# A change to a kernel

A Trainium2 kernel in raw Bass. Each change is traced through the code before it is run; then its result is given, and at the end why.

## The inputs

From the reference program:

~~~python
D_MODEL = 1024
BATCH = 1
SEQ = 256
DEPTH = 2
CONV_WIDTH = D_MODEL // 2
CONV_GROUPS = 8
CONV_KERNEL = 31
N_HEADS = 8
HEAD_DIM = 64
N_KV_HEADS = 2
GQA = N_HEADS // N_KV_HEADS
ATTN_WIDTH = N_HEADS * HEAD_DIM
KV_WIDTH = N_KV_HEADS * HEAD_DIM
MIX_WIDTH = CONV_WIDTH + ATTN_WIDTH
N_BRANCH = 3
IN_WIDTH = 2 * CONV_WIDTH + ATTN_WIDTH + 6 * KV_WIDTH + N_HEADS * N_BRANCH
CMP_BLOCK = 32
CMP_STRIDE = 16
CMP_HIDDEN = 256
SEL_BLOCK = 64
SEL_TOPK = 8
WINDOW = 512
Q_BLOCK = 128
FORCE_BONUS = 1e4
NEG_INF = -1e30
D_FF = 2816
N_EXPERTS = 8
TOP_K = 2
D_FF_EXPERT = 3584
N_DENSE = (DEPTH + 1) // 2
N_MOE = DEPTH // 2
EPS = 1e-6
kernel_name = "hymba_conformer_nsa_moe_block"
_drawn_inputs = setup_inputs
def setup_inputs(seed: int = 0) -> dict:
    key = jax.random.key(seed)
    ks = jax.random.split(key, 32)
    def nrm(k, shape, scale):
        return jax.random.normal(k, shape, jnp.float32) * scale
    L, Dh = DEPTH, HEAD_DIM
    return {
        "x": nrm(ks[0], (BATCH, SEQ, D_MODEL), 1.0),
        "attn_norm_g": 1.0 + nrm(ks[1], (L, D_MODEL), 0.02),
        "w_in": nrm(ks[2], (L, D_MODEL, IN_WIDTH), D_MODEL ** -0.5),
        "conv_dw_w": nrm(ks[3], (L, CONV_KERNEL, CONV_WIDTH), CONV_KERNEL ** -0.5),
        "conv_dw_b": nrm(ks[4], (L, CONV_WIDTH), 0.02),
        "conv_ln_g": 1.0 + nrm(ks[5], (L, CONV_WIDTH), 0.02),
        "conv_ln_b": nrm(ks[6], (L, CONV_WIDTH), 0.02),
        "q_norm_g": 1.0 + nrm(ks[7], (L, Dh), 0.02),
        "k_norm_g": 1.0 + nrm(ks[8], (L, N_BRANCH, Dh), 0.02),
        "cmp_pos_k": nrm(ks[9], (L, CMP_BLOCK, Dh), 0.1),
        "cmp_pos_v": nrm(ks[10], (L, CMP_BLOCK, Dh), 0.1),
        "cmp_k_w1": nrm(ks[11], (L, CMP_BLOCK * Dh, CMP_HIDDEN), (CMP_BLOCK * Dh) ** -0.5),
        "cmp_k_b1": nrm(ks[12], (L, CMP_HIDDEN), 0.02),
        "cmp_k_w2": nrm(ks[13], (L, CMP_HIDDEN, Dh), CMP_HIDDEN ** -0.5),
        "cmp_k_b2": nrm(ks[14], (L, Dh), 0.02),
        "cmp_v_w1": nrm(ks[15], (L, CMP_BLOCK * Dh, CMP_HIDDEN), (CMP_BLOCK * Dh) ** -0.5),
        "cmp_v_b1": nrm(ks[16], (L, CMP_HIDDEN), 0.02),
        "cmp_v_w2": nrm(ks[17], (L, CMP_HIDDEN, Dh), CMP_HIDDEN ** -0.5),
        "cmp_v_b2": nrm(ks[18], (L, Dh), 0.02),
        "w_out": nrm(ks[19], (L, MIX_WIDTH, D_MODEL), MIX_WIDTH ** -0.5),
        "ffn_norm_g": 1.0 + nrm(ks[20], (L, D_MODEL), 0.02),
        "dense_w1": nrm(ks[21], (N_DENSE, D_MODEL, D_FF), D_MODEL ** -0.5),
        "dense_w3": nrm(ks[22], (N_DENSE, D_MODEL, D_FF), D_MODEL ** -0.5),
        "dense_w2": nrm(ks[23], (N_DENSE, D_FF, D_MODEL), D_FF ** -0.5),
        "router_w": nrm(ks[24], (N_MOE, D_MODEL, N_EXPERTS), D_MODEL ** -0.5),
        "moe_w1": nrm(ks[25], (N_MOE, N_EXPERTS, D_MODEL, D_FF_EXPERT), D_MODEL ** -0.5),
        "moe_w3": nrm(ks[26], (N_MOE, N_EXPERTS, D_MODEL, D_FF_EXPERT), D_MODEL ** -0.5),
        "moe_w2": nrm(ks[27], (N_MOE, N_EXPERTS, D_FF_EXPERT, D_MODEL), D_FF_EXPERT ** -0.5),
    }
def setup_inputs(seed=0):
    import zlib
    import numpy as np
    out = dict(_drawn_inputs(seed))
    spreads = {}
    factors = {'q_norm_g': 2.689,
     'k_norm_g': 4.149,
     'cmp_pos_k': 3.113,
     'cmp_k_b1': 8.0,
     'cmp_k_b2': 6.557,
     'cmp_v_b1': 2.822,
     'cmp_v_b2': 3.737}
    for name, (base, spread) in spreads.items():
        noise = np.random.default_rng([zlib.crc32(name.encode()), seed]).standard_normal(out[name].shape)
        drawn = base * np.exp(spread * noise) if base else spread * noise
        out[name] = __import__('jax').numpy.asarray(drawn.astype(out[name].dtype))
    for name, factor in factors.items():
        out[name] = (out[name] * factor).astype(out[name].dtype)
    return out
~~~

## The kernel

This version passes the check below. Parts that the changes do not touch are left out, as marked.

~~~python
from contextlib import ExitStack
import concourse.bass as bass
from concourse import mybir
P = 128
BANK = 512
ALU = mybir.AluOpType
ACT = mybir.ActivationFunctionType
F32 = mybir.dt.float32
F32R = mybir.dt.float32r
I32 = mybir.dt.int32
AX_X = mybir.AxisListType.X
NEG = -1e30
EPS = 1e-6
def hymba_trunk(nc, x, w_in, cmp_k_w1, cmp_v_w1, w_out, dense_w1, dense_w3, dense_w2,
                moe_w1, moe_w3, moe_w2, small, rows, router, out):
    S, D = x.shape
    L = w_in.shape[0]
    CONV = w_out.shape[1] // 2
    HD, KV, G = 64, 2, 4
# ... lines 20 to 22 left out
    NCMP = (S - CMP_BLOCK) // CMP_STRIDE + 1
    CPAD = 32
    MC = CPAD + NCMP
    HID = cmp_k_w1.shape[2]
# ... lines 27 to 29 left out
    KD = D // P
    NH = D // BANK
# ... lines 32 to 37 left out
    FCH = FE // BANK
# ... lines 39 to 42 left out
    col, at = {}, 0
# ... lines 44 to 48 left out
    SLOTS, SLOT, PIECE, RAW, SPLIT = 4, 8 * BANK, 4 * BANK, 7, 3
    DG = 2 * P
    NDG = FD // DG
# ... lines 52 to 63 left out
    slot_of = {key: n for n, key in enumerate(slots)}
    halved = [key for key in slots if key[0] == "win" and key[2] < 2]
    turn_of = {key: len([o for o in slots[:n + 1] if o not in halved and slot_of[o] % SLOTS == n % SLOTS])
               for n, key in enumerate(slots)}
    piece_of = {key: n for n, key in enumerate(pieces)}
    BASE = len(pieces)
# ... lines 70 to 76 stand in the diff
    HALF, QUARTER = P // 2, P // 4
    SHARED = tuple(((2, n * QUARTER, QUARTER, 0), (n, HALF, QUARTER, QUARTER), (n, 0, QUARTER, HALF),
                    (n, QUARTER, QUARTER, HALF + QUARTER)) for n in range(2))
    MIXED = (((0, 0, P, 0),), ((1, 0, HALF, 0), (2, 0, HALF, HALF)))
    PAIRED = (((0, 0, HALF, 0), (1, 0, HALF, HALF)),)
    WHOLE = (((0, 0, P, 0),), ((0, P, P, 0),))
# ... lines 83 to 129 stand in the diff
            at.append(at[-1] + n)
        return at, again
    PARTS = tally([len(order) for order in FETCH], len(FETCH_AGAIN))
    USES = tally([len(uses(lanes)) for lanes in LANES], len(uses(WHOLE)))
    STEPS = tally([FCH * len(lanes) for lanes in LANES], FCH * len(WHOLE))
    OWN, FOUR = tally([len(lanes) for lanes in LANES], len(WHOLE)), tally([4] * TURNS, 4)
    COPIED = tally([2 * len(lanes) for lanes in LANES], 2 * len(WHOLE))
    SUMS = tally([2 * BLOCKS * len(lanes) for lanes in LANES], 2 * BLOCKS * len(WHOLE))
    SELECTS = tally([NT * sum(len(readers(lane)) for lane in lanes) for lanes in LANES], NT * len(WHOLE))
    def places():
        free, got, filled = list(FIRST_PARTS), [], [0] * RING
        until = {}
        for t, lanes in enumerate(LANES):
            last = last_uses(lanes)
            for what in FETCH[t]:
                if free:
                    s, after = free.pop(0), None
# ... lines 147 to 149 left out
                until[s] = USES[0][t] + last[what]
                filled[s] += 1
# ... lines 152 to 157 stand in the diff
            return ctx.enter_context(nc.sbuf_tensor(name, shape, dt))
        def sem(name):
# ... lines 160 to 162 left out
        assert SHIFT * 4 == 64
# ... lines 164 to 173 left out
        ident = sb("ident", [P, P])
        before = sb("before", [P, P])
# ... lines 176 to 213 left out
        def carve(sizes):
            at, got = 0, []
# ... lines 216 to 252 left out
        hn_flat = hn[:].rearrange("p i d -> p (i d)")
# ... lines 254 to 261 left out
        cpT = sq_[:, 0:NT * BANK].rearrange("p (i n) -> p i n", i=NT)
# ... lines 263 to 265 left out
        hT_hi, hT_lo = sb_d("hT_hi", [P, KD, S], F32R), sb_d("hT_lo", [P, KD, S], F32R)
        dact_hi, dact_lo = sb_d("dact_hi", [P, 2, 2, S], F32R), sb_d("dact_lo", [P, 2, 2, S], F32R)
        dsg, dact = sb_d("dsg", [P, 2, 2 * S]), sb_d("dact", [P, 2, 2 * S])
        dense_phase.close()
# ... lines 270 to 277 stand in the diff
        selT = sb_e("selT", [P, 2, S])
        slot_weight = sb_e("slot_weight", [P, 2])
        key, rank, room, extra = sb_e("key", [P, E]), sb_e("rank", [P, E]), sb_e("room", [P, E]), sb_e("extra", [P, E])
        above, perm = sb_e("above", [P, E, E]), sb_e("perm", [P, E, E])
        moved = sb_e("moved", [P, NT, E, E])
# ... lines 283 to 289 stand in the diff
        glu_arrived = [sem(f"glu{h}_arrived") for h in range(2)]
        slot_arrived = [sem(f"slot{s}_arrived") for s in range(SLOTS)]
        piece_arrived = [sem(f"piece{s}_arrived") for s in range(RAW)]
        part_arrived = [sem(f"part{s}_arrived") for s in range(RING)]
# ... lines 294 to 323 left out
        w_hi_ready, w_lo_ready, w_used = sem("w_hi_ready"), sem("w_lo_ready"), sem("w_used")
# ... lines 325 to 333 left out
        sg_ready, act_ready = sem("sg_ready"), sem("act_ready")
        actT_psum, actT_ready = sem("actT_psum"), sem("actT_ready")
        sel_ready, own_psum, own_ready = sem("sel_ready"), sem("own_psum"), sem("own_ready")
        xs_psum, xs_ready = sem("xs_psum"), sem("xs_ready")
        down_psum, summed, back_psum, added = sem("down_psum"), sem("summed"), sem("back_psum"), sem("added")
# ... lines 339 to 366 left out
        def last_read(key):
            kind, l, c = key
# ... lines 369 to 373 left out
        def wait_slot(eng, kind, l, c):
            n = slot_of[kind, l, c]
            eng.wait_ge(slot_arrived[n % SLOTS], 16 * turn_of[kind, l, c])
        def wait_raw(eng, t):
            eng.wait_ge(piece_arrived[t % RAW], 16 * (t // RAW + 1))
        def part(s):
            if s < 2 * SLOTS:
                home, at = ring, s
            elif s < 2 * SLOTS + 2 * SPLIT:
                home, at = scratch, s - 2 * SLOTS
            else:
                home, at = ring_more, s - 2 * SLOTS - 2 * SPLIT
            return home[:, at * PIECE:(at + 1) * PIECE]
        def nth(j, counts, n):
            at, again = counts
            return at[j] + n if isinstance(j, int) else j * again + (at[TURNS] + n)
        def used(j, lanes, key):
            return nth(j, USES, BASE + uses(lanes).index(key) + 1)
        def step(lanes, c, n, sub=0):
# ... lines 393 to 404 stand in the diff
            if isinstance(j, int):
                s, turn, _ = PLACE[PARTS[0][j] + PART[j][key]]
# ... lines 407 to 413 stand in the diff
            return slice(n * P + tile[3], n * P + tile[3] + tile[2])
        units = [(0, 0, 0, 4), (0, 1, 0, 4), (1, 0, 0, 2), (1, 0, 2, 2), (1, 1, 0, 2), (1, 1, 2, 2)]
# ... lines 416 to 422 left out
        GLU_BANK = (0, 6, 7, 5)
        Z_COUNT, Z_BANK = ((5, 6), (1, 2), (3, 4)), ((0, 5), (2, 1), (4, 3))
        MEAN_BANK, VAR_BANK, DEV_BANK = (0, 1), (4, 6), (3, 1)
        ZDUP_BANK, HID_BANK, KC_BANK, CS_BANK = (6, 7), 2, 6, 7
        Q_BANK, K_BANK, CPT_BANK, O_BANK = (4, 0), (1, 3), (4, 6), (3, 0)
        Q_TURN, K_TURN, CONV_COUNT = (2, 4), (1, 3), (94, 124)
        S_BANK = ((7, 5), (4, 2), (1, 3), (6, 5), (2, 0), (1, 7))
        PT_BANK = ((0, 7), (4, 5), (4, 6), (5, 6), (5, 6), (0, 7))
# ... lines 431 to 437 stand in the diff
        def _(sp):
            for i in range(NT):
                sp.dma_start(x_sb[:, i, :], x[i * P:(i + 1) * P, :]).then_inc(x_loaded[i], 16)
            tenant = {}
            for key in stream:
                if key in slot_of:
                    n = slot_of[key]
                    parts, dst, arrived = (2 * (n % SLOTS), 2 * (n % SLOTS) + 1), slot(n), slot_arrived[n % SLOTS]
                else:
                    t = piece_of[key]
                    parts, dst, arrived = (place(t),), raw(t), piece_arrived[t % RAW]
                for before_it in dict.fromkeys(tenant[q] for q in parts if q in tenant):
                    sp.wait_ge(*last_read(before_it))
                tenant.update({q: key for q in parts})
                src, k, m = source(*key)
                dst = dst[:, 0:k * m].rearrange("p (k n) -> p k n", k=k)
                if key in halved:
                    sp.dma_start(dst[:, :, 0:S], src[:, :, 0:S]).then_inc(glu_arrived[0], 16)
                    if key[2] == 1:
                        for c in range(2):
                            sp.dma_start(view("win", key[1], c)[:, :, S:BANK],
                                         source("win", key[1], c)[0][:, :, S:BANK]).then_inc(glu_arrived[1], 16)
                else:
                    sp.dma_start(dst, src).then_inc(arrived, 16)
# ... lines 462 to 464 left out
            def fetch(w, s, kind, c, at):
                w1, w3, w2 = w
                if kind == "e2":
                    f = CHUNK[c] * FB + 2 * at
# ... lines 469 to 477 stand in the diff
                for m, (kind, c, half, who) in enumerate(FETCH[t], PARTS[0][t]):
                    s, _, after = PLACE[m]
                    if after is not None:
                        sp.wait_ge(w_used, BASE + after)
                    elif s in tenant:
                        sp.wait_ge(*last_read(tenant[s]))
                    elif s < 2 * SLOTS + 2 * SPLIT:
                        sp.wait_ge(o_psum, NT * L)
                    else:
                        sp.wait_ge(*last_read(("wout", L - 1, NH - 1)))
                    if who not in w:
                        if RANKS[t][who] == 0:
                            w[who] = weights(0)
                        else:
                            sp.wait_ge(order_ready, 1)
# ... lines 493 to 495 left out
            sp.wait_ge(trips_ready, 1)
            more = sp.value_load(trips_i[0:1, 0:1], min_val=0, max_val=1)
            with sp.If(more > 0):
                freed = [last_uses(WHOLE)[key] for key in FETCH_AGAIN]
                sp.wait_ge(w_used, BASE + USES[0][TURNS])
                with sp.Fori(0, E) as j:
                    w = weights(j)
                    for m, (kind, c, half, _) in enumerate(FETCH_AGAIN):
# ... lines 504 to 510 stand in the diff
                n, i = divmod(q, NT)
                sp.wait_ge(added, FOUR[0][TURNS - 1] + q + 1)
                sp.dma_start(out[i * P:(i + 1) * P, n * BANK:(n + 1) * BANK],
                             x_sb[:, i, n * BANK:(n + 1) * BANK]).then_inc(stored, 16)
            sp.wait_ge(stored, 16 * NT * NH)
        @block.gpsimd
        def _(pl):
            nc.gpsimd.memset(ident[:], 0.0).then_inc(const_step, 1)
# ... lines 519 to 534 left out
            nc.gpsimd.memset(tie[:, 0:1], float(16 * S * E)).then_inc(tie_ready, 1)
# ... lines 536 to 553 left out
            for l in range(L):
# ... lines 555 to 559 left out
                def squares(h):
                    pl.wait_ge(centred_ready, 2 * l + h + 1)
                    part = slice(2 * h, 2 * h + 2)
# ... lines 563 to 609 left out
        def _(sc):
# ... lines 611 to 635 left out
            for l in range(L):
# ... lines 637 to 812 left out
                if l == 0:
                    for g in range(NDG + 1):
                        if g >= 1:
                            sc.wait_ge(dact_ready, g)
                            if g >= 3:
                                sc.wait_ge(w_used, piece_of["d2", 0, g - 3] + 1)
# ... lines 819 to 821 left out
                        if g < NDG:
                            sc.wait_ge(w_used, piece_of["d1", 0, g] + 1)
# ... lines 824 to 829 left out
            for q in range(4):
                i, h = divmod(q, 2)
                sc.wait_ge(hback_psum, q + 1)
                nc.scalar.copy(h_rows[:, i, h * BANK:(h + 1) * BANK], bank[HBACK_BANK[q]][:]).then_inc(h_ready, 1)
            sc.wait_ge(lse_ready, 1)
            nc.scalar.activation(rv[:, 3, :], rv[:, 2, :], ACT.Exp).then_inc(lexp_ready, 1)
            nc.scalar.activation(cstat[:, 1:2], ones[:, 0:1], ACT.Silu)
            def gathered(j, lanes, q):
# ... lines 838 to 877 stand in the diff
                turn(t, LANES[t], LANES[t + 1] if t + 1 < TURNS else None)
            sc.wait_ge(trips_ready, 1)
            more = sc.value_load(trips_i[0:1, 0:1], min_val=0, max_val=1)
            with sc.If(more > 0):
                with sc.Fori(0, E) as j:
                    nc.scalar.activation(cstat[:, 1:2], ones[:, 0:1], ACT.Silu)
                    for q in range(4):
                        gathered(j, WHOLE, q)
                    turn(j, WHOLE)
        @block.vector
        def _(dv):
# ... lines 889 to 905 left out
            def normalise(m):
# ... lines 907 to 911 left out
                if m > 0:
                    dv.wait_ge(w_used, BASE)
# ... lines 914 to 933 left out
            def add_to_x(b, i, n):
                part = x_sb[:, i, n * BANK:(n + 1) * BANK]
# ... lines 936 to 1275 left out
            def chosen_slots(slots, numbers, column):
                for i in range(NT):
                    V.tensor_scalar(sel[:, i, slots], numbers, pos_tab[:, i, bass.ds(column, 1)], None,
                                    ALU.is_equal).then_inc(sel_ready, 1)
# ... lines 1280 to 1291 left out
            def select_again(j):
                dv.wait_ge(own_psum, nth(j, OWN, 0))
# ... lines 1294 to 1314 left out
            link(V.tensor_reduce(mcount[:, 0:1], order_f[:], AX_X, ALU.max))
            link(V.tensor_scalar(mcount[:, 0:1], mcount[:, 0:1], 0.0, None, ALU.is_gt))
# ... lines 1317 to 1360 stand in the diff
            more = dv.value_load(trips_i[0:1, 0:1], min_val=0, max_val=1)
            with dv.If(more > 0):
                with dv.Fori(0, E) as j:
                    select_again(j)
                    turn(j, WHOLE)
                    add_back(j)
        @block.tensor
        def _(pe):
# ... lines 1369 to 1386 left out
            for l in range(L):
# ... lines 1388 to 1395 left out
                def z_product(c, i):
# ... lines 1397 to 1399 left out
                    dst = bank[Z_BANK[c][i]][:, 0:w.shape[2]]
                    if c == 2:
                        product(dst, lambda k: hT[:, k, r], lambda k: w[:, k, :], range(KD)).then_inc(z_psum, 1)
                        return
                    for part in range(2):
                        pe.wait_ge(z_lo_ready, 4 * l + 2 * (1 - c) + part + 1)
# ... lines 1406 to 1411 left out
                def glu_product(c):
# ... lines 1413 to 1416 left out
                    if c in glu_hi:
                        for half in range(2):
                            pe.wait_ge(glu_lo_ready, 4 * l + 2 * (c - 1) + half + 1)
                            dst, hi, lo = bank[GLU_BANK[c]][:, half * S:(half + 1) * S], glu_hi[c][:, half], glu_lo[c][:, half]
# ... lines 1421 to 1703 left out
                if l == 1:
# ... lines 1705 to 1708 left out
                    route(1, range(4, KD)).then_inc(logit_psum, 1)
                    token_rows(1)
                if l == 0:
                    keep_busy(3, 20)
                    pe.wait_ge(hTs_ready, 3)
                    def up(kind, g):
                        t = piece_of[kind, 0, g]
                        pe.wait_ge(w_lo_ready, t + 1)
                        if g >= 2:
                            pe.wait_ge(dact_ready, g - 1)
                        hi, lo = split_views(t, KD)
                        for f in range(2):
                            dst = bank[(4 if kind == "d1" else 6) + g % 2][:, f * S:(f + 1) * S]
                            c = slice(f * P, (f + 1) * P)
                            for k in range(KD):
                                if k == KD // 2:
                                    pe.wait_ge(hTs_ready, 4)
                                T.matmul(dst, hi[:, k, c], hT_hi[:, k, :], start=(k == 0), stop=False)
                                T.matmul(dst, hi[:, k, c], hT_lo[:, k, :], start=False, stop=False)
                                last = T.matmul(dst, lo[:, k, c], hT_hi[:, k, :], start=False, stop=(k == KD - 1))
                        last.then_inc(w_used, 1)
                    def down(g):
                        t = piece_of["d2", 0, g]
                        pe.wait_ge(w_lo_ready, t + 1)
                        pe.wait_ge(dact_lo_ready, g + 1)
                        hi, lo = split_views(t, 2)
                        order = [(f, n, i) for f in range(2) for n in range(NH) for i in range(NT)]
                        if g == NDG - 1:
                            order.sort(key=lambda o: o[2])
                        for f, n, i in order:
                            first, end = g == 0 and f == 0, g == NDG - 1 and f == 1
                            c = slice(n * BANK, (n + 1) * BANK)
                            dst, r = bank[2 * n + i][:], slice(i * P, (i + 1) * P)
                            T.matmul(dst, dact_hi[:, g % 2, f, r], hi[:, f, c], start=first, stop=False)
                            T.matmul(dst, dact_hi[:, g % 2, f, r], lo[:, f, c], start=False, stop=False)
                            last = T.matmul(dst, dact_lo[:, g % 2, f, r], hi[:, f, c], start=False, stop=end)
                            if end and (n, i) == (NH - 1, 0):
                                last.then_inc(dense_done, 1)
                        last.then_inc(w_used, 1)
                    for g in range(NDG):
                        up("d1", g)
                        up("d3", g)
                        if g >= 1:
                            down(g - 1)
                    down(NDG - 1)
            keep_busy(2, 5)
            pe.wait_ge(chosen_ready, 1)
            chosen = rt[:, 5]
            T.matmul(bank[POS_BANK][:, COUNT0:COUNT0 + E], ones[:], chosen[:, 0, :], start=True, stop=False)
# ... lines 1758 to 1836 stand in the diff
                    for tile in lanes[n]:
                        last = T.matmul(bank[b][rows_of(tile), S:S + 1], sel[:, i, slots_of(n, tile)],
                                        wgt_tab[:, i, bass.ds(columns[tile[0]], 1)], start=(i == 0), stop=(i == NT - 1))
# ... lines 1840 to 1892 stand in the diff
            pe.wait_ge(trips_ready, 1)
            more = pe.value_load(trips_i[0:1, 0:1], min_val=0, max_val=1)
# ... lines 1895 to 1902 stand in the diff
    import numpy as np
# ... lines 1904 to 1907 left out
    B, S, D = a["x"].shape
    L, P = a["w_in"].shape[0], 128
    HD, KV, G = 64, 2, 4
    def cols(v):
# ... lines 1912 to 1937 left out
    for name, v in args:
        v = np.ascontiguousarray(v)
        arrays["in_" + name] = v
        aps.append(nc.dram_tensor("in_" + name, v.shape, mb.dt.from_np(v.dtype), kind="ExternalInput").ap())
# ... lines 1942 to 1945 left out
~~~

## The check

Each version is built for the chip and then run in the instruction-level simulator with its race detector on. The run must end, and the outputs must be finite and agree with the reference within bounds. A version can fail by a data race, a semaphore race, a deadlock, NaN or inf, wrong values, a read of memory that it has not written, or a refusal by the build. The simulator fills memory that was never written with NaN and refuses most reads of bytes that still belong to an earlier tile.

## Change 1, to the kernel above

~~~diff
--- before.py
+++ after.py
@@ -70,7 +70,7 @@
     assert E == 8 and BASE % SPLIT == 0
     RING, EXTRA, RING_AGAIN = 16, 2, 14
     FIRST_PARTS = (4, 5, 6, 7, 8, 9, 10, 11, 12, 13, 0, 1, 2, 3, 14, 15)
-    SUBS = (2, 2, 2, 1)
+    SUBS = (4, 3)
     BLOCKS = len(SUBS)
     CHUNK = tuple(sum(SUBS[:c]) for c in range(BLOCKS))
     assert sum(SUBS) == FCH
@@ -83,47 +83,46 @@
     RANKS = ((0, 2, 3), (1, 4, 5), (6, 7))
     LANES = (SHARED, MIXED, PAIRED)
     TURNS = len(LANES)
-    LEAD = 5
+    EARLY = 10
     def readers(lane):
         return tuple(dict.fromkeys(tile[0] for tile in lane))
+    def pieces_of(kind, c):
+        return 2 * SUBS[c] if kind == "e2" else KD
     def uses(lanes):
         order = []
-        def up(kind, c, n):
-            order.extend((kind, c, part, x, n) for part in range(2 * SUBS[c]) for x in readers(lanes[n]))
-        def down(c, n):
-            order.extend(("e2", c, part, x, n) for part in range(2 * SUBS[c]) for x in readers(lanes[n]))
         for c in range(BLOCKS):
-            for n in range(len(lanes)):
-                up("e1", c, n)
-                if c >= 1 and n == len(lanes) - 1 and n > 0:
-                    down(c - 1, 0)
-            for n in range(len(lanes)):
-                up("e3", c, n)
-                if c >= 1 and n == len(lanes) - 1:
-                    down(c - 1, n)
-        for n in range(len(lanes)):
-            down(BLOCKS - 1, n)
+            for kind in ("e1", "e3", "e2"):
+                for n in range(len(lanes)):
+                    order.extend((kind, c, part, x, n) for part in range(pieces_of(kind, c)) for x in readers(lanes[n]))
         return order
-    def fetches(lanes, lead):
+    def fetches(lanes, early):
         order = list(dict.fromkeys(key[:4] for key in uses(lanes)))
-        if lead == 0:
-            return order
-        own = [key for key in order if key[3] == 0 and key[0] != "e2"]
-        got, ahead, met = own[:2 * lead], own[2 * lead:], 0
-        for key in order:
-            if key not in own:
-                got.append(key)
-            else:
-                met += 1
-                if met > lead and ahead:
-                    got.append(ahead.pop(0))
-        return got + ahead
+        own = [key for key in order if key[3] == 0 and key[0] != "e2"][:early]
+        return own + [key for key in order if key not in own]
     def last_uses(lanes):
         return {key[:4]: n + 1 for n, key in enumerate(uses(lanes))}
-    FETCH = [fetches(lanes, LEAD if t == 0 else 0) for t, lanes in enumerate(LANES)]
+    FETCH = [fetches(lanes, EARLY if t == 0 else 0) for t, lanes in enumerate(LANES)]
     FETCH_AGAIN = fetches(WHOLE, 0)
     PART = [{key: m for m, key in enumerate(order)} for order in FETCH]
     PART_AGAIN = {key: m for m, key in enumerate(FETCH_AGAIN)}
+    def phases(lanes, scattering, gathering, at):
+        order = []
+        for c in range(BLOCKS):
+            for n in range(len(lanes)):
+                order.append(("e1", c, n))
+                if scattering and (c, n) == (0, 0):
+                    order.append("back")
+            order += [("e3", c, n) for n in range(len(lanes))]
+            if gathering and c == BLOCKS - 1:
+                order.append("xs")
+            order += [("e2", c, n) for n in range(len(lanes))]
+        return {what: (at + m) % 2 for m, what in enumerate(order)}
+    SIDE, at = [], 1
+    for t, lanes in enumerate(LANES):
+        SIDE.append(phases(lanes, t > 0, t + 1 < TURNS, at))
+        at += len(SIDE[t])
+    SIDE_AFTER, SIDE_AGAIN = at % 2, phases(WHOLE, False, False, 1)
+    assert len(SIDE_AGAIN) % 2 == 0
     def tally(each_turn, again):
         at = [0]
         for n in each_turn:
@@ -152,6 +151,8 @@
                 got.append((s, filled[s], after))
         return got, filled
     PLACE, FILLED = places()
+    AGAIN = len(FETCH_AGAIN)
+    FILLED_AGAIN = [len(range(s, AGAIN, RING_AGAIN)) for s in range(RING_AGAIN)]
     ctx = ExitStack()
     with ctx:
         def sb(name, shape, dt=F32):
@@ -270,8 +271,8 @@
         def sb_e(name, shape, dt=F32):
             return expert_phase.enter_context(nc.sbuf_tensor(name, shape, dt))
         h_rows = sb_e("h_rows", [P, NT, D])
-        actT = sb_e("actT", [P, 2, 2 * BANK])
-        act = sb_e("act", [P, 2, 2 * BANK])
+        actT = sb_e("actT", [P, 4 * BANK])
+        act_more = sb_e("act_more", [P, 4 * BANK])
         ring_more = sb_e("ring_more", [P, EXTRA * PIECE])
         ye = sb_e("ye", [P, 2, D])
         sel = sb_e("sel", [P, NT, 2 * P])
@@ -283,7 +284,7 @@
         order_f, order_i = sb_e("order_f", [P, E]), sb_e("order_i", [P, E], I32)
         iota_x = sb_e("iota_x", [P, QUARTER + HALF])
         xs = hT
-        sg = hn_flat[:, 0:4 * BANK].rearrange("p (a n) -> p a n", a=2)
+        act = (hn_flat[:, 0:4 * BANK], act_more[:])
         expert_phase.close()
         bank = [ctx.enter_context(nc.psum_tensor(f"bank{b}", [P, BANK], F32)) for b in range(8)]
         x_loaded, par_loaded = [sem(f"x{i}_loaded") for i in range(NT)], sem("par_loaded")
@@ -393,12 +394,22 @@
             return CHUNK[c] * len(lanes) + n * SUBS[c] + sub
         def sums(lanes, c, n):
             return 2 * (c * len(lanes) + n)
-        def up_pair(lanes, kind, c, n):
-            return UP_PAIR[((2 * c + (kind == "e3")) * len(lanes) + n) % 3]
-        def turn_bank(lanes, c, n, sub):
-            return DOWN_BANK[sub if c < BLOCKS - 1 else n]
-        def last_part(c):
-            return 2 * SUBS[c] - 1
+        def banks(j, what):
+            return SIDES[SIDE[j][what] if isinstance(j, int) else SIDE_AGAIN[what]]
+        def gather_banks(j):
+            return SIDES[SIDE[j - 1]["xs"] if isinstance(j, int) and j > 0 else 0]
+        def scatter_banks(j):
+            return SIDES[(SIDE[j + 1]["back"] if j + 1 < TURNS else SIDE_AFTER) if isinstance(j, int) else 1]
+        def turn_bank(j, c, n, sub):
+            return banks(j, ("e2", c, n))[(sub + 2) % 4]
+        def down_bank(j, c, n, h):
+            return banks(j, ("e2", c, n))[2 + h]
+        def up_done(j, lanes, kind, c, n):
+            return used(j, lanes, (kind, c, KD - 1, readers(lanes[n])[-1], n))
+        def all_steps(j, lanes, c, n):
+            return nth(j, STEPS, step(lanes, c, n, SUBS[c] - 1) + 1)
+        def all_sums(j, lanes, c, n):
+            return nth(j, SUMS, sums(lanes, c, n) + 2)
         def part_place(j, key):
             return PLACE[PARTS[0][j] + PART[j][key]][0] if isinstance(j, int) else PART_AGAIN[key] % RING_AGAIN
         def wait_part(eng, j, key):
@@ -407,7 +418,7 @@
                 eng.wait_ge(part_arrived[s], 16 * turn)
             else:
                 turn, s = divmod(PART_AGAIN[key], RING_AGAIN)
-                eng.wait_ge(part_arrived[s], j * (16 * (PARTS[1] // RING_AGAIN)) + 16 * (FILLED[s] + turn + 1))
+                eng.wait_ge(part_arrived[s], j * (16 * FILLED_AGAIN[s]) + 16 * (FILLED[s] + turn + 1))
         def rows_of(tile):
             return slice(tile[3], tile[3] + tile[2])
         def slots_of(n, tile):
@@ -431,7 +442,7 @@
         WO_BANK = ((4, 3), (2, 5))
         TR_BANK = ((4, 5, 6, 7), (0, 6, 7, 1))
         LN0 = 24
-        UP_PAIR, DOWN_BANK, XS_BANK, BACK_BANK = ((0, 1), (2, 3), (4, 5)), (6, 7), (2, 3, 4, 5), (6, 7, 4, 5)
+        SIDES = ((0, 1, 2, 3), (4, 5, 6, 7))
         HBACK_BANK, POS_BANK, COUNT0 = (3, 4, 6, 5), 1, 32
         block = ctx.enter_context(nc.Block())
         @block.sync
@@ -469,9 +480,9 @@
                     src = w2[f * P:(f + 2) * P, :].rearrange("(p k) n -> p k n", k=2)
                     dst = part(s).rearrange("p (k n) -> p k n", k=2)
                 else:
-                    k, n = 4 // SUBS[c], SUBS[c] * BANK
-                    src = (w1 if kind == "e1" else w3)[:, k * at:k * at + k, CHUNK[c] * BANK:CHUNK[c] * BANK + n]
-                    dst = part(s).rearrange("p (k n) -> p k n", k=k)
+                    n = SUBS[c] * BANK
+                    src = (w1 if kind == "e1" else w3)[:, at, CHUNK[c] * BANK:CHUNK[c] * BANK + n]
+                    dst = part(s)[:, 0:n]
                 sp.dma_start(dst, src).then_inc(part_arrived[s], 16)
             for t in range(TURNS):
                 w = {}
@@ -504,7 +515,8 @@
                         if m >= RING_AGAIN:
                             sp.wait_ge(w_used, nth(j, USES, BASE + freed[m - RING_AGAIN]))
                         else:
-                            sp.wait_ge(w_used, nth(j, USES, BASE + freed[m - RING_AGAIN] - USES[1]))
+                            last = m + RING_AGAIN * (FILLED_AGAIN[m] - 1)
+                            sp.wait_ge(w_used, nth(j, USES, BASE + freed[last] - USES[1]))
                         fetch(w, m % RING_AGAIN, kind, c, half)
                 sp.wait_ge(added, FOUR[0][TURNS] + E * FOUR[1])
             for q in range(NT * NH):
@@ -838,40 +850,34 @@
                 sc.wait_ge(xs_psum, nth(j, FOUR, q + 1))
                 width = len(lanes) * P
                 nc.scalar.copy(xs[:, 2 * q:2 * q + 2, 0:width],
-                               bank[XS_BANK[q]][:].rearrange("p (k s) -> p k s", k=2)[:, :, 0:width]).then_inc(xs_ready, 1)
+                               bank[gather_banks(j)[q]][:].rearrange("p (k s) -> p k s", k=2)[:, :, 0:width]).then_inc(xs_ready, 1)
             def silu(j, lanes, c, n):
-                sc.wait_ge(w_used, used(j, lanes, ("e1", c, last_part(c), readers(lanes[n])[-1], n)))
-                if c >= 1:
-                    sc.wait_ge(act_ready, nth(j, STEPS, step(lanes, c - 1, n, SUBS[c - 1] - 1) + 1))
+                sc.wait_ge(w_used, up_done(j, lanes, "e1", c, n))
                 for sub in range(SUBS[c]):
-                    nc.scalar.activation(sg[:, n, sub * BANK:(sub + 1) * BANK], bank[up_pair(lanes, "e1", c, n)[sub]][:],
+                    nc.scalar.activation(act[n][:, sub * BANK:(sub + 1) * BANK], bank[banks(j, ("e1", c, n))[sub]][:],
                                          ACT.Silu).then_inc(sg_ready, 1)
             def turned(j, lanes, c, n):
                 for sub in range(SUBS[c]):
                     sc.wait_ge(actT_psum, nth(j, STEPS, step(lanes, c, n, sub) + 1))
-                    b = turn_bank(lanes, c, n, sub)
-                    nc.scalar.copy(actT[:, n, sub * BANK:(sub + 1) * BANK], bank[b][:]).then_inc(actT_ready, 1)
+                    nc.scalar.copy(actT[:, sub * BANK:(sub + 1) * BANK],
+                                   bank[turn_bank(j, c, n, sub)][:]).then_inc(actT_ready, 1)
             def own_slots(j, n):
                 sc.wait_ge(own_psum, nth(j, OWN, n + 1))
-                nc.scalar.copy(selT[:, n, :], bank[DOWN_BANK[n]][:, 0:S]).then_inc(own_ready, 1)
-                nc.scalar.copy(slot_weight[:, n:n + 1], bank[DOWN_BANK[n]][:, S:S + 1]).then_inc(own_ready, 1)
+                b = bank[banks(j, ("e2", 0, 0))[n]]
+                nc.scalar.copy(selT[:, n, :], b[:, 0:S]).then_inc(own_ready, 1)
+                nc.scalar.copy(slot_weight[:, n:n + 1], b[:, S:S + 1]).then_inc(own_ready, 1)
             def turn(j, lanes, following=None):
                 for c in range(BLOCKS):
-                    silu(j, lanes, c, 0)
-                    if c >= 1:
-                        turned(j, lanes, c - 1, 0)
-                    for n in range(1, len(lanes)):
+                    for n in range(len(lanes)):
                         silu(j, lanes, c, n)
-                        if c >= 1:
-                            turned(j, lanes, c - 1, n)
                     if c == 0:
                         for n in range(len(lanes)):
                             own_slots(j, n)
-                if following is not None:
-                    for q in range(4):
-                        gathered(j + 1, following, q)
-                for n in range(len(lanes)):
-                    turned(j, lanes, BLOCKS - 1, n)
+                    if c == BLOCKS - 1 and following is not None:
+                        for q in range(4):
+                            gathered(j + 1, following, q)
+                    for n in range(len(lanes)):
+                        turned(j, lanes, c, n)
             for q in range(4):
                 gathered(0, LANES[0], q)
             for t in range(TURNS):
@@ -1317,44 +1323,41 @@
             V.tensor_copy(trips_i[:], mcount[:, 0:1]).then_inc(trips_ready, 1)
             dv.wait_ge(trips_ready, 1)
             def gated(j, lanes, c, n):
-                dv.wait_ge(w_used, used(j, lanes, ("e3", c, last_part(c), readers(lanes[n])[-1], n)))
+                dv.wait_ge(w_used, up_done(j, lanes, "e3", c, n))
                 for sub in range(SUBS[c]):
                     dv.wait_ge(sg_ready, nth(j, STEPS, step(lanes, c, n, sub) + 1))
                     cols = slice(sub * BANK, (sub + 1) * BANK)
-                    V.tensor_tensor(act[:, n, cols], sg[:, n, cols], bank[up_pair(lanes, "e3", c, n)[sub]][:],
+                    V.tensor_tensor(act[n][:, cols], act[n][:, cols], bank[banks(j, ("e3", c, n))[sub]][:],
                                     ALU.mult).then_inc(act_ready, 1)
             def summing(j, lanes, c, n):
-                dv.wait_ge(w_used, used(j, lanes, ("e2", c, last_part(c), readers(lanes[n])[-1], n)))
+                dv.wait_ge(w_used, used(j, lanes, ("e2", c, 2 * SUBS[c] - 1, readers(lanes[n])[-1], n)))
                 if c == 0:
                     dv.wait_ge(own_ready, nth(j, COPIED, 2 * (n + 1)))
                 for h in range(NH):
                     cols = slice(h * BANK, (h + 1) * BANK)
+                    b = bank[down_bank(j, c, n, h)]
                     if c == 0:
-                        V.tensor_scalar(ye[:, n, cols], bank[DOWN_BANK[h]][:], slot_weight[:, n:n + 1], None,
+                        V.tensor_scalar(ye[:, n, cols], b[:], slot_weight[:, n:n + 1], None,
                                         ALU.mult).then_inc(summed, 1)
                     else:
                         dv.wait_ge(summed, nth(j, SUMS, sums(lanes, c - 1, n) + h + 1))
-                        V.scalar_tensor_tensor(out=ye[:, n, cols], in0=bank[DOWN_BANK[h]][:], scalar=slot_weight[:, n:n + 1],
+                        V.scalar_tensor_tensor(out=ye[:, n, cols], in0=b[:], scalar=slot_weight[:, n:n + 1],
                                                in1=ye[:, n, cols], op0=ALU.mult, op1=ALU.add).then_inc(summed, 1)
             def add_back(j):
-                for q, b in enumerate(BACK_BANK):
+                for q, b in enumerate(scatter_banks(j)):
                     n, i = divmod(q, NT)
                     dv.wait_ge(back_psum, nth(j, FOUR, q + 1))
                     add_to_x(b, i, n).then_inc(added, 1)
             def turn(j, lanes, following=None):
+                if isinstance(j, int) and j > 0:
+                    add_back(j - 1)
                 for c in range(BLOCKS):
-                    if c == 0 and isinstance(j, int) and j > 0:
-                        add_back(j - 1)
-                    if c >= 1 and len(lanes) > 1:
-                        summing(j, lanes, c - 1, 0)
                     for n in range(len(lanes)):
                         gated(j, lanes, c, n)
-                    if c >= 1:
-                        summing(j, lanes, c - 1, len(lanes) - 1)
-                    if c == 1 and following is not None:
+                    for n in range(len(lanes)):
+                        summing(j, lanes, c, n)
+                    if c == 0 and following is not None:
                         select(following)
-                for n in range(len(lanes)):
-                    summing(j, lanes, BLOCKS - 1, n)
             for t in range(TURNS):
                 turn(t, LANES[t], t + 1 if t + 1 < TURNS else None)
             add_back(TURNS - 1)
@@ -1758,79 +1761,98 @@
             T.matmul(bank[POS_BANK][:, COUNT0:COUNT0 + E], ones[:], chosen[:, 1, :], start=False, stop=True)
             T.matmul(bank[POS_BANK][:, 0:NT * E], before[:], chosen.rearrange("p i e -> p (i e)"), start=True, stop=False)
             T.matmul(bank[POS_BANK][:, E:2 * E], ones[:], chosen[:, 0, :], start=False, stop=True).then_inc(pos_psum, 1)
-            def gather(lanes, q):
+            def gather(j, lanes, q):
                 width = len(lanes) * P
                 for k in range(2):
                     kk = 2 * q + k
                     for i in range(NT):
-                        last = T.matmul(bank[XS_BANK[q]][:, k * S:k * S + width], h_rows[:, i, kk * P:(kk + 1) * P],
+                        last = T.matmul(bank[gather_banks(j)[q]][:, k * S:k * S + width], h_rows[:, i, kk * P:(kk + 1) * P],
                                         sel[:, i, 0:width], start=(i == 0), stop=(i == NT - 1))
                 last.then_inc(xs_psum, 1)
-            def piece(j, key):
-                return part(part_place(j, key)).rearrange("p (k n) -> p k n", k=2 if key[0] == "e2" else 4)
             def arrived(j, lanes, n, kind, c, at):
                 w = {}
                 for x in readers(lanes[n]):
                     if x not in [y for lane in lanes[:n] for y in readers(lane)]:
                         wait_part(pe, j, (kind, c, at, x))
-                    k = 2 if kind == "e2" else 4 // SUBS[c]
-                    w[x] = part(part_place(j, (kind, c, at, x))).rearrange("p (k n) -> p k n", k=k)
+                    w[x] = part(part_place(j, (kind, c, at, x)))
                 return w
             def last_tiles(lane):
                 return [max(t for t, tile in enumerate(lane) if tile[0] == x) for x in readers(lane)]
-            def up(j, lanes, kind, c, n):
-                number = (2 * c + (kind == "e3")) * len(lanes) + n
-                if number >= 3:
-                    (c0, third), n0 = divmod((number - 3) // len(lanes), 2), (number - 3) % len(lanes)
-                    pe.wait_ge(act_ready if third else sg_ready, nth(j, STEPS, step(lanes, c0, n0, SUBS[c0] - 1) + 1))
-                subs, ks = SUBS[c], 4 // SUBS[c]
-                for at in range(2 * subs):
-                    if number == 0:
-                        pe.wait_ge(xs_ready, nth(j, FOUR, 3 if ks * at < KD // 2 else 4))
-                    w = arrived(j, lanes, n, kind, c, at)
-                    for k in range(ks):
-                        kk = ks * at + k
-                        for sub in range(subs):
-                            dst = bank[up_pair(lanes, kind, c, n)[sub]]
-                            for t, tile in enumerate(lanes[n]):
-                                mm = T.matmul(dst[rows_of(tile), :], xs[:, kk, slots_of(n, tile)],
-                                              w[tile[0]][:, k, sub * BANK:(sub + 1) * BANK],
-                                              start=(kk == 0), stop=(kk == KD - 1))
-                                if k == ks - 1 and sub == subs - 1 and t in last_tiles(lanes[n]):
-                                    mm.then_inc(w_used, 1)
-            def transposes(j, lanes, c, n):
-                if c == 0 and n == 0:
-                    pe.wait_ge(own_ready, nth(j, COPIED, 2 * len(lanes)))
-                elif c < BLOCKS - 1 or n == 0:
-                    before_it = sums(lanes, c, n)
-                    pe.wait_ge(summed, nth(j, SUMS, before_it))
+            def vacated(j, lanes, kind, c, n, scattering):
+                single = len(lanes) == 1
+                if kind == "e1" and c == 0 and n == 0:
+                    if isinstance(j, int) and j > 0:
+                        pe.wait_ge(summed, SUMS[0][j] - 2)
+                elif kind == "e1" and c == 0:
+                    if scattering:
+                        pe.wait_ge(sg_ready, all_steps(j, lanes, 0, 0))
+                elif kind == "e1" and single:
+                    pe.wait_ge(act_ready, all_steps(j, lanes, c - 1, 0))
+                elif kind == "e1":
+                    pe.wait_ge(summed, all_sums(j, lanes, c - 1, n))
+                elif single and c >= 1:
+                    pe.wait_ge(summed, all_sums(j, lanes, c - 1, 0))
+                elif scattering and not single and c == 0 and n == 0:
+                    pe.wait_ge(added, nth(j, FOUR, 0))
+                else:
+                    pe.wait_ge(sg_ready, all_steps(j, lanes, c, n))
+            def up(j, lanes, kind, c, n, scattering):
+                vacated(j, lanes, kind, c, n, scattering)
+                for kk in range(KD):
+                    if kind == "e1" and c == 0 and n == 0 and kk % 2 == 0:
+                        pe.wait_ge(xs_ready, nth(j, FOUR, kk // 2 + 1))
+                    w = arrived(j, lanes, n, kind, c, kk)
+                    for sub in range(SUBS[c]):
+                        dst = bank[banks(j, (kind, c, n))[sub]]
+                        for t, tile in enumerate(lanes[n]):
+                            mm = T.matmul(dst[rows_of(tile), :], xs[:, kk, slots_of(n, tile)],
+                                          w[tile[0]][:, sub * BANK:(sub + 1) * BANK],
+                                          start=(kk == 0), stop=(kk == KD - 1))
+                            if sub == SUBS[c] - 1 and t in last_tiles(lanes[n]):
+                                mm.then_inc(w_used, 1)
+            def transposes(j, lanes, c, n, gathering):
+                if gathering and c == BLOCKS - 1:
+                    if n == 0:
+                        pe.wait_ge(act_ready, all_steps(j, lanes, c, len(lanes) - 1))
+                    else:
+                        pe.wait_ge(xs_ready, FOUR[0][j + 2])
+                elif len(lanes) > 1:
+                    pe.wait_ge(act_ready, all_steps(j, lanes, c, n))
+                else:
+                    pe.wait_ge(sg_ready, all_steps(j, lanes, c, n))
                 for sub in range(SUBS[c]):
                     pe.wait_ge(act_ready, nth(j, STEPS, step(lanes, c, n, sub) + 1))
+                    if c == 0 and n == 0 and sub == 2:
+                        pe.wait_ge(own_ready, nth(j, COPIED, 2 * len(lanes)))
                     for k in range(FB):
                         f = (sub * FB + k // 2 * 2) * P + k % 2
-                        last = T.transpose(bank[turn_bank(lanes, c, n, sub)][:, k * P:(k + 1) * P],
-                                           act[:, n, f:f + 2 * P - 1:2], ident[:])
+                        last = T.transpose(bank[turn_bank(j, c, n, sub)][:, k * P:(k + 1) * P],
+                                           act[n][:, f:f + 2 * P - 1:2], ident[:])
                     last.then_inc(actT_psum, 1)
             def down(j, lanes, c, n):
-                pe.wait_ge(actT_ready, nth(j, STEPS, step(lanes, c, n if c < BLOCKS - 1 else len(lanes) - 1, SUBS[c] - 1) + 1))
-                if c == BLOCKS - 1 and n > 0:
-                    pe.wait_ge(summed, nth(j, SUMS, sums(lanes, c, n)))
                 parts = 2 * SUBS[c]
                 for at in range(parts):
+                    if at % 2 == 0:
+                        sub = max(at // 2, 1)
+                        pe.wait_ge(actT_ready, nth(j, STEPS, step(lanes, c, n, sub) + 1))
                     w = arrived(j, lanes, n, "e2", c, at)
                     for k in range(2):
                         f0 = (2 * at + k) * P
                         start, end = at == 0 and k == 0, at == parts - 1 and k == 1
                         for h in range(NH):
                             for t, tile in enumerate(lanes[n]):
-                                mm = T.matmul(bank[DOWN_BANK[h]][rows_of(tile), :],
-                                              actT[:, n, f0 + tile[3]:f0 + tile[3] + tile[2]],
-                                              w[tile[0]][:, k, h * BANK:(h + 1) * BANK], start=start, stop=end)
+                                mm = T.matmul(bank[down_bank(j, c, n, h)][rows_of(tile), :],
+                                              actT[:, f0 + tile[3]:f0 + tile[3] + tile[2]],
+                                              w[tile[0]][:, k * D + h * BANK:k * D + (h + 1) * BANK], start=start, stop=end)
                                 if k == 1 and h == NH - 1 and t in last_tiles(lanes[n]):
                                     mm.then_inc(w_used, 1)
-            def own_slots(j, lanes, n, columns):
-                b = DOWN_BANK[n]
+            def own_slots(j, lanes, n, columns, scattering):
+                b = banks(j, ("e2", 0, 0))[n]
                 pe.wait_ge(trips_ready, 1)
+                if len(lanes) == 1 and scattering:
+                    pe.wait_ge(added, nth(j, FOUR, 0))
+                elif len(lanes) > 1:
+                    pe.wait_ge(act_ready, all_steps(j, lanes, 0, 0))
                 for i in range(NT):
                     T.transpose(bank[b][:, i * P:(i + 1) * P], sel[:, i, n * P:(n + 1) * P], ident[:])
                 for i in range(NT):
@@ -1840,53 +1862,37 @@
                 last.then_inc(own_psum, 1)
             def scatter(j, lanes):
                 pe.wait_ge(summed, nth(j, SUMS, 2 * BLOCKS * len(lanes)))
-                for q, b in enumerate(BACK_BANK):
+                for q, b in enumerate(scatter_banks(j)):
                     h, i = divmod(q, NT)
                     for n in range(len(lanes)):
                         last = T.matmul(bank[b][:], selT[:, n, i * P:(i + 1) * P], ye[:, n, h * BANK:(h + 1) * BANK],
                                         start=(n == 0), stop=(n == len(lanes) - 1))
                     last.then_inc(back_psum, 1)
             def turn(j, lanes, columns, previous=None, following=None):
+                scattering = previous is not None
                 for c in range(BLOCKS):
-                    up(j, lanes, "e1", c, 0)
-                    if c == 0 and previous is not None:
-                        scatter(j - 1, previous)
-                    if c >= 1:
-                        transposes(j, lanes, c - 1, 0)
-                    if len(lanes) > 1:
-                        up(j, lanes, "e1", c, 1)
-                        if c >= 1:
-                            down(j, lanes, c - 1, 0)
-                    if c == 0 and not (isinstance(j, int) and j == 0):
-                        pe.wait_ge(added, nth(j, FOUR, 0))
-                    up(j, lanes, "e3", c, 0)
+                    for n in range(len(lanes)):
+                        up(j, lanes, "e1", c, n, scattering)
+                        if scattering and c == 0 and n == 0:
+                            scatter(j - 1, previous)
+                    for n in range(len(lanes)):
+                        up(j, lanes, "e3", c, n, scattering)
                     if c == 0:
-                        own_slots(j, lanes, 0, columns)
-                    if len(lanes) > 1:
-                        if c >= 1:
-                            transposes(j, lanes, c - 1, 1)
-                        up(j, lanes, "e3", c, 1)
-                        if c == 0:
-                            own_slots(j, lanes, 1, columns)
-                    if c >= 1:
-                        down(j, lanes, c - 1, len(lanes) - 1)
-                if following is not None:
-                    pe.wait_ge(sel_ready, SELECTS[0][j + 2])
-                    pe.wait_ge(sg_ready, STEPS[0][j + 1])
-                    gather(following, 0)
-                    gather(following, 1)
-                    pe.wait_ge(act_ready, STEPS[0][j + 1] - 1)
-                    gather(following, 2)
-                    gather(following, 3)
-                for n in range(len(lanes)):
-                    transposes(j, lanes, BLOCKS - 1, n)
-                for n in range(len(lanes)):
-                    down(j, lanes, BLOCKS - 1, n)
+                        for n in range(len(lanes)):
+                            own_slots(j, lanes, n, columns, scattering)
+                    if c == BLOCKS - 1 and following is not None:
+                        pe.wait_ge(sel_ready, SELECTS[0][j + 2])
+                        pe.wait_ge(act_ready, all_steps(j, lanes, c, 0))
+                        for q in range(4):
+                            gather(j + 1, following, q)
+                    for n in range(len(lanes)):
+                        transposes(j, lanes, c, n, following is not None)
+                        down(j, lanes, c, n)
             keep_busy(2, 3)
             pe.wait_ge(sel_ready, SELECTS[0][1])
             pe.wait_ge(h_ready, 4)
             for q in range(4):
-                gather(LANES[0], q)
+                gather(0, LANES[0], q)
             for t in range(TURNS):
                 turn(t, LANES[t], RANKS[t], LANES[t - 1] if t > 0 else None, LANES[t + 1] if t + 1 < TURNS else None)
             scatter(TURNS - 1, LANES[TURNS - 1])
@@ -1895,8 +1901,9 @@
             with pe.If(more > 0):
                 with pe.Fori(0, E) as j:
                     pe.wait_ge(sel_ready, nth(j, SELECTS, SELECTS[1]))
+                    pe.wait_ge(added, nth(j, FOUR, 0))
                     for q in range(4):
-                        gather(WHOLE, q)
+                        gather(j, WHOLE, q)
                     turn(j, WHOLE, (j + E,))
                     scatter(j, WHOLE)
 def kernel(**inputs):
~~~

### Trace

1. Hunks in order.
- `SUBS` goes from (2,2,2,1) to (4,3), so `BLOCKS` = 2 and `CHUNK` = (0,4).
- `LEAD` becomes `EARLY` = 10. `uses` and `fetches` are rewritten, and `phases`/`SIDE` assign PSUM sides.
- `AGAIN` and `FILLED_AGAIN` count ring fills in the runtime loop.
- `actT` becomes one [P,2048] buffer. `act` becomes two [P,2048] buffers, one in `hn_flat`, one in `act_more`; `sg` goes.
- New helpers cover banks and semaphore counts. `SIDES` replaces `UP_PAIR`, `DOWN_BANK`, `XS_BANK`, `BACK_BANK`.
- SP loads one k row per up piece, and its loop waits change.
- The ScalarE, VectorE and TensorE turn bodies are reordered, with new waits.

2. Space and shapes. `actT` was 2*1024 and is 2048 floats; `act_more` equals the old `act`. `act[0]` is `hn_flat[:, 0:2048]`, the range `sg` had. Growth is zero. Up piece: n = 2048 or 1536 floats, at most `PIECE` = 2048. Down piece: 2*1024. The transposes' largest f is (12+2)*128+1 = 1793, and its slice ends at 2048, inside the buffer. Row order in `down` (f0 = (2at+k)*P) matches the stepped transposes and the "(p k) n" load with k = 2.

3. Does `uses` match the order of `w_used` increments? TensorE runs e1 lane 0, e1 lane 1, e3 lanes, then transposes/down lane 0, then lane 1; `uses` lists e1, e3, e2, each by lane, then part, then reader. SHARED lane 0 has readers (2,0) with last tiles 0 and 3, so the increments come in reader order. An up phase has 8 parts; a down phase has 8 for c=0 and 6 for c=1. They agree.

4. Can the weight ring deadlock? Turn 0 first fetches e1 parts 0..7 and e3 parts 0,1 of reader 0, then six e1 parts of reader 2: 16 slots. The next is (e1,0,6,2), and (e1,0,0,0) is finished after lane 0 part 0, before part 6. At part 6, four of reader 0's pieces and six of reader 2's are live, ten in all. In later phases at most eight shared pieces persist. The slot choice in `places` lies partly in left-out lines; room exists for any earliest-release choice.

5. Runtime loop: 46 pieces over 14 slots. Slots 0..3 fill 4 times, slots 4..13 fill 3 times. For slot 3, last = 3+14*3 = 45; for slot 4, 4+14*2 = 32. Those are the true last tenants. `wait_part` uses j*16*`FILLED_AGAIN[s]`, which matches. A piece m-14 is always in an earlier phase, since phases have at most 8 pieces. `assert len(SIDE_AGAIN) % 2 == 0`: 12 entries, holds.

6. Sides. Turn 0 starts at 1: e1 = 1,0; e3 = 1,0; e2 = 1,0; then e1 = 1,0; e3 = 1,0; xs = 1; e2 = 0,1. Turn 1 starts at 14: e1 lane 0 = 0, back = 1, e1 lane 1 = 0, e3 = 1,0; e2 = 1,0; e1 = 1,0; e3 = 1,0; xs = 1; e2 = 0,1. Turn 2 starts at 28: e1 = 0, back = 1, e3 = 0, e2 = 1, e1 = 0, e3 = 1, e2 = 0. `SIDE_AFTER` = 35 % 2 = 1.

7. Turn 0 banks. The first gather writes 0..3. e1 lane 0 writes 4..7 and has waited for `xs_ready` 4 by kk=6, so e1 lane 1 may write 0..3. e3 lane 0 waits `sg_ready` 4 and lane 1 waits 8: the silu reads are over. `own_slots` takes banks 4 and 5 after `act_ready` 4. Transposes take 6,7,4,5; sub 2 waits `own_ready` 4. `down` writes 6 and 7, and `sub = max(at // 2, 1)` makes it await both copies from those banks. That wait is exactly what the bank reuse needs.

8. Is shared `actT` overwritten under a reader? `turned` for lane 1 waits `actT_psum` from transposes issued after `down` lane 0. The Trainium skill's tensor engine page says matmuls start and complete in program order, so those reads are done. The same fact covers silu of c=1 writing `act[n]`: its `w_used` wait is past transposes of c=0. In-place `gated` waits `sg_ready`; it has one PSUM input, legal for VectorE.

9. Block 1 of turn 0. e1 lane 0 waits summed 2, lane 1 waits 4; the banks holding transposes were copied before `down` ended. Gather to side 1 waits `act_ready` through step(1,0,2)+1 = 11. Transposes lane 0 on side 0 wait all 14; lane 1 on side 1 waits `xs_ready` 8. `xs` is overwritten only after `xs_psum`, issued behind e3. VectorE does `select` after summing c=0, so `sel_ready` can arrive. No cycle appears: ScalarE copies the gather before `turned`, in TensorE's order.

10. Turn 1. e1 lane 0 on side 0 waits summed 8-2 = 6, the sum of (1,0). Scatter waits 8 and uses side 1; bank 5's last reader was the xs copy. e1 lane 1 repeats side 0 and waits `sg_ready` 14+4. e3 lane 0 on side 1 waits added 4. `ye` is rewritten after `add_back`, `selT` after an `own_psum` behind scatter.

11. Turn 2. First e1 waits 16-2 = 14. e3 repeats side 0 under `sg_ready`. `own_slots` on side 1 waits added 8. e1 c=1 on side 0 waits `act_ready` of c=0; e3 c=1 on side 1 waits the c=0 sums; e2 c=1 waits `sg_ready`. The last scatter on side 1 follows all the `act_ready` waits of the transposes.

12. Runtime loop. Gather goes to side 0 after added of the previous trip; e1 lane 0 then has side 1, free by that same wait. Last e2 is side 0 and summed before scatter; scatter uses side 1. Next trip's gather is safe.

13. First entry. Gather now writes banks 0 and 1 where before it took 2..5. Bank 1 is `POS_BANK`. The gather waits `sel_ready` for turn 0, whose selections need sorted positions and so, in all likelihood, the VectorE reads of both the counts and the positions. `h_ready` 4 covers `HBACK_BANK` (3,4,6,5). Whether some other reader of bank 0 or 1 is still outstanding lies in left-out lines; that stays open.

14. First write of `act_more` is now ScalarE's rather than VectorE's. It waits `w_used` of e1 lane 1, behind `sel_ready` and `h_ready`, so earlier owners on TensorE and VectorE are ordered. Removed names (`piece`, `last_part`, `LEAD`) have no printed use left.

15. Weighing: every printed bank reuse, count and buffer reuse closes. The riskiest new access is the first gather into banks 0 and 1, closed by `pe.wait_ge(sel_ready, SELECTS[0][1])` as far as the lines show. The next riskiest is the shared `actT`, closed by the `actT_psum` wait. The forecast is a pass, with the remaining doubt in unseen lines around `POS_BANK`.

Verdict before the run: it passes the check (chance of passing: 82 in 100).

### Result

The version passed the check. It also gave the right result on a Trainium2 chip.

## Why change 1 passed

A near version failed with a data race:

~~~text
PsumBankConflict: PSUM bank conflict (core 0): PE WRITE(bank2) and the earlier Activation READ(bank2) both use PSUM bank 2, partitions 0-31, and nothing orders them: the earlier instruction is Activation instruction #363 and engine PE is only synchronized with Activation instructions through #361.
Prior Instruction I-2907 : ACT Activation out=[dt.float32@hn_set+1024:[[2048, 128], [1, 512]]] in=[dt.float32@bank2_set:[[512, 128], [1, 512]], 0, 1, 0] func=ActivationFunctionType.Silu  update:S[sg_ready]++1
[cut]
~~~

From that version to this one:

~~~diff
--- before.py
+++ after.py
@@ -1817,6 +1817,8 @@
                     else:
                         pe.wait_ge(xs_ready, FOUR[0][j + 2])
-                elif n > 0:
+                elif len(lanes) > 1:
                     pe.wait_ge(act_ready, all_steps(j, lanes, c, n))
+                else:
+                    pe.wait_ge(sg_ready, all_steps(j, lanes, c, n))
                 for sub in range(SUBS[c]):
                     pe.wait_ge(act_ready, nth(j, STEPS, step(lanes, c, n, sub) + 1))
~~~

The tightest place is turn 2, block 1, where `PAIRED` has one lane. `phases` puts e1 on side 0, e3 on side 1 and e2 on side 0 again. The silus read banks 0, 1, 2; `turn_bank` sends transpose sub 0 to bank 2. At c = 1, e3 waits for the block 0 sums and for its weight pieces, so it orders no block 1 silu. The per-sub `act_ready` wait for sub 0 proves only that the first silu ended.

In `transposes`, `pe.wait_ge(sg_ready, all_steps(j, lanes, c, n))` waits for all three. The near version lacked that branch. Its message shows a Silu reading bank 2 into `hn_set+1024`, which is sub 2 of `act[0]`, with PE synchronized through #361 and not #363. The PE instruction is not named; it is likely the transpose of sub 0.

The changed branch also gives lane 0 an `act_ready` wait in two-lane turns. It matters in block 1 of the runtime loop, where e3 lane 0 and e2 lane 0 share side 1 and `gated` may still read bank 6; no printed run isolates that case.

The rule is the Trainium skill's PSUM page: accesses by two engines to one bank and quadrant must be ordered, and the hardware does not arbitrate. The message applies the same rule.

The trace in hindsight. The forecast was right. Step 11 decided it with "e2 c=1 waits `sg_ready`", but it did not say that side 0 still held silu reads or that e3 left them unordered; step 15 then ranked the first gather and `actT` as riskiest. Step 12 passed over the transposes of block 1 in the loop, where the two-lane `act_ready` wait is needed. Step 4 left the slot choice open because lines of `places` are left out, and step 13 rested on "in all likelihood" for the readers of banks 0 and 1. The pass settles both for the run made; whether the runtime loop ran is not shown.

To carry over. When a kernel alternates PSUM bank sets by a phase count, list for each lane count and block the last reader of every reused bank, and check that the writer is ordered after the sub-step of that reader that reads the bank, since a wait on a first sub-step orders only that one.
